# A change to a kernel

A Trainium2 kernel in raw Bass. Each change is traced through the code before it is run; then its result is given, and at the end why.

## The inputs

From the reference program:

~~~python
D_MODEL = 1024
BATCH = 1
SEQ = 256
DEPTH = 1
CHUNK = 64
N_PREV_CHUNKS = 8
HEAD_DIM = 64
N_HEADS_A = 8
REL_CLIP = 128
N_HEADS_B = 8
N_KV_B = 2
N_IDX_HEADS = 8
IDX_DIM = 64
TOPK_MAX = 256
Q_BLOCK = 128
ROPE_THETA = 500000.0
ROT_DIM = HEAD_DIM // 4
D_FF = 2816
EPS = 1e-6
WIDTH_A = N_HEADS_A * HEAD_DIM
WIDTH_B = N_HEADS_B * HEAD_DIM
WIDTH_KV_B = N_KV_B * HEAD_DIM
SPLIT_SIZES = (WIDTH_A, WIDTH_A, WIDTH_A,
               WIDTH_B, WIDTH_KV_B, WIDTH_KV_B,
               N_IDX_HEADS * IDX_DIM, IDX_DIM,
               N_IDX_HEADS,
               D_MODEL, D_MODEL)
D_IN = sum(SPLIT_SIZES)
DEPTH_2 = 4
N_MIXERS = 3
SB_HEADS = 16
SB_HEAD_DIM = D_MODEL // SB_HEADS
SB_Q_BLOCK = 128
CONV_WIDTH = 3
GLA_HEADS = 4
GLA_DK = D_MODEL // 2
GLA_DV = D_MODEL
GLA_DK_HEAD = GLA_DK // GLA_HEADS
GLA_DV_HEAD = GLA_DV // GLA_HEADS
GLA_GATE_RANK = 16
GLA_GATE_NORMALIZER = 16.0
GLA_CHUNK = 64
D_FF_2 = 4 * D_MODEL
RMS_EPS = 1e-6
_drawn_inputs = setup_inputs
def setup_inputs(seed=0):
    out = dict(first_inputs(seed))
    for name, value in second_inputs(seed + 1).items():
        if name != "x":
            out[name + "_2"] = value
    return out
def setup_inputs(seed=0):
    import zlib
    import numpy as np
    out = dict(_drawn_inputs(seed))
    spreads = {}
    factors = {'n3_g': 3.928, 'gla_b_gate_2': 3.127, 'gla_head_norm_2': 6.81}
    for name, (base, spread) in spreads.items():
        noise = np.random.default_rng([zlib.crc32(name.encode()), seed]).standard_normal(out[name].shape)
        drawn = base * np.exp(spread * noise) if base else spread * noise
        out[name] = __import__('jax').numpy.asarray(drawn.astype(out[name].dtype))
    for name, factor in factors.items():
        out[name] = (out[name] * factor).astype(out[name].dtype)
    return out
~~~

## The kernel

This version passes the check below. Parts that the changes do not touch are left out, as marked.

~~~python
from contextlib import ExitStack
import numpy as np
import concourse.bass as bass
from concourse import mybir
F32 = mybir.dt.float32
F32R = mybir.dt.float32r
I32 = mybir.dt.int32
SIGN = -2 ** 31
ALU = mybir.AluOpType
ACT = mybir.ActivationFunctionType
AX_X = mybir.AxisListType.X
P = 128
SEQ = 256
NT = SEQ // P
D = 1024
KT = D // P
BANK = 512
PANELS = 4
PART = PANELS * BANK
EPS = 1e-6
# ... lines 21 to 47 left out
def stage_list():
    st = []
    def add(kind, **kw):
# ... lines 51 to 68 left out
    for s in st:
        s.update({"n_" + k: v for k, v in run.items()})
        kind = s["kind"]
        if kind in QK_BANKS:
# ... lines 73 to 93 left out
        if kind in ("branch", "mix_gla"):
            run["y"] += 1
        if kind in ("mix_sb", "mix_conv"):
            run["xt"] += 1
        if kind in ("out", "gated", "squared"):
            run["acc"] += 1
        if kind in ("out", "branch"):
# ... lines 101 to 111 left out
        elif kind in ("gated", "squared"):
            iters, downs = (FF1_ITERS, 1) if kind == "gated" else (FF2_ITERS, 2)
# ... lines 114 to 121 left out
    for before, s in zip(st, st[1:]):
# ... lines 123 to 141 left out
    at, places = s["n_part"], {}
# ... lines 143 to 157 left out
        kind, n = s["kind"], s["n_part"]
        if kind in ("gated", "squared"):
# ... lines 160 to 218 left out
def build(nc, x_in, x_turned, w_parts, gains, first_in, const_in, suffix_in, bias_line, conv_w, gla_low, gla_up, gla_b, out):
    STAGES, TOTAL = stage_list()
    with ExitStack() as ctx:
        def sb(name, shape, dt=F32):
            return ctx.enter_context(nc.sbuf_tensor(name, shape, dt))
        def sem(name):
            return ctx.enter_context(nc.semaphore(name))
# ... lines 226 to 235 left out
        gain = sb("gain", [P, D])
# ... lines 237 to 243 left out
        stat = sb("stat", [P, 10, 6])
        gstat = sb("gstat", [P, 8, 8])
# ... lines 246 to 249 left out
        ps = ctx.enter_context(nc.psum_tensor("ps", [P, 8, BANK], F32))
        ident, gcol = first[:, 0:P], first[:, P:P + TOTAL["column"] * KT]
        Y = arena[:, 0:2048].rearrange("p (t d) -> p t d", t=NT)
        R = arena[:, 2048:3072].rearrange("p (t f) -> p t f", t=NT)
        H = [arena[:, 3072:4096].rearrange("p (t f) -> p t f", t=NT), arena[:, 0:1024].rearrange("p (t f) -> p t f", t=NT)]
        JUNK = [arena[:, 2048:3072], arena[:, 3072:4096]]
        SUM_NORM, FINAL_NORM, ROW_NORM = 0, 2, 4
        RS, NEG_RS = 7, 8
        EG = arena[:, 4096:4608].rearrange("p (t f) -> p t f", t=NT)
        BIAS = arena[:, 4608:6656].rearrange("p (h k) -> p h k", h=8)
# ... lines 260 to 311 left out
        def acc_tile(t):
            return ps[:, 2 * t:2 * t + 2, :].rearrange("p b n -> p (b n)")
# ... lines 314 to 321 left out
        gain_in = sem("gain_in")
        first_in_sem = sem("first_in")
        gcol_in = sem("gcol_in")
# ... lines 325 to 330 stand in the diff
        low_gained = sem("low_gained")
        norm_ready = sem("norm_ready")
        bank0_squared = sem("bank0_squared")
        sum_ready = sem("sum_ready")
        offset_ready = sem("offset_ready")
        var_ready = sem("var_ready")
        root_ready = sem("root_ready")
# ... lines 338 to 343 left out
        acc_ready = sem("acc_ready")
# ... lines 345 to 364 left out
        dve_step = sem("dve_step")
# ... lines 366 to 426 left out
        state_ready = sem("state_ready")
        go_ready = sem("go_ready")
        swish_ready = sem("swish_ready")
# ... lines 430 to 435 stand in the diff
            return SMALL if mix["kind"] == "mix_ab" and BANK * j == C_SMALL else BANK
        def lin_bank(j, t):
            return 4 + 2 * (j % 2) + t
# ... lines 439 to 447 left out
        def swish_half(t, half):
            return (proj[:, t, half * BANK:(half + 1) * BANK],
                    proj[:, t, 2 * D + half * BANK:2 * D + (half + 1) * BANK])
        FREED = parts_freed(STAGES)
        COLUMNS = part_columns(STAGES, PARTS)
# ... lines 453 to 458 left out
        def wait_freed(eng, n):
            name, count = FREED[n]
            eng.wait_ge({"w_used": w_used, "job_done": job_done, "acc_ready": acc_ready, "br_ready": br_ready,
                         "br_tile": br_tile}[name], count)
        def acc_bank(s, t, c):
            return 2 * NT * (s["n_acc"] - 1) + 2 * t + c + 1
# ... lines 465 to 481 left out
        class Steps:
            def __init__(self, eng, s):
                self.eng, self.s, self.n = eng, s, 0
            def mark(self, ins):
                self.n += 1
                ins.then_inc(self.s, 1)
# ... lines 488 to 494 left out
        def _(sp):
            def load_part(n):
                if n >= LOS:
                    wait_freed(sp, n - LOS)
                if n == 0:
                    sp.dma_start(X_TURNED[:, 0:2, :], x_turned[:, 0:2, :]).then_inc(x_turned_in[0], 16)
                    for kk in range(2):
                        cols = slice(kk * BANK, (kk + 1) * BANK)
                        sp.dma_start(raw[0][:, cols], w_parts[0, :, cols]).then_inc(panel_in[kk], 16)
                    sp.dma_start(X_TURNED[:, 2:4, :], x_turned[:, 2:4, :]).then_inc(x_turned_in[1], 16)
                    sp.dma_start(raw[0][:, PART // 2:PART], w_parts[0, :, PART // 2:PART]).then_inc(raw_in[0], 16)
                    sp.dma_start(X_TURNED[:, 4:KT, :], x_turned[:, 4:KT, :]).then_inc(x_turned_in[2], 16)
                    return
                if n in (1, 2):
                    sp.dma_start(raw[n][:, 0:PART // 2], w_parts[n, :, 0:PART // 2]).then_inc(half_in[n - 1], 16)
                    sp.dma_start(raw[n][:, PART // 2:PART], w_parts[n, :, PART // 2:PART]).then_inc(raw_in[n], 16)
# ... lines 511 to 513 left out
            def load_gain(q):
                if q >= 1:
                    sp.wait_ge(gain_used, q)
                sp.dma_start(gain[:], gains[q:q + 1, :].to_broadcast([P, D])).then_inc(gain_in, 16)
            def load_x(t):
                sp.dma_start(x[:, t, :], x_in[t * P:(t + 1) * P, :]).then_inc(x_tile_in[t], 16)
            def load_tables():
                sp.dma_start(const[:], const_in).then_inc(const_sem, 16)
                sp.dma_start(SUFFIX_STAGE, suffix_in).then_inc(suffix_in_sem, 16)
                for dst, src in ((cw[:], conv_w), (wlow[:], gla_low), (wup[:], gla_up), (bgate[:], gla_b)):
                    sp.dma_start(dst, src).then_inc(small_sem, 16)
            before = {}
            for index, s in enumerate(STAGES):
                if s["kind"] == "bound" and s["add"] == "rms" or s["kind"] == "mix_gla":
                    weighted = [b for b in STAGES[:index] if b["kind"] in ("gated", "squared", "lin")][-1]
# ... lines 529 to 534 left out
            for index, s in enumerate(STAGES):
                kind = s["kind"]
                if kind in WEIGHTED:
                    for n in range(s["n_part"], STAGES[index + 1]["n_part"]):
                        if n in before:
                            load_gain(before[n])
                        if n in (2, 3):
                            load_x(n - 2)
                        if n == 5:
                            load_tables()
# ... lines 545 to 557 stand in the diff
            split = [0, 0]
            nc.scalar.add_instruction(mybir.InstLoadActFuncSet(
                name=nc.get_next_instruction_name(), act_func_set_id=EXP_LN_SET, engine=mybir.EngineType.Activation))
            act.dma_start(gcol, first_in[:, P:P + TOTAL["column"] * KT]).then_inc(gcol_in, 16)
            act.dma_start(ident, first_in[:, 0:P]).then_inc(first_in_sem, 16)
            def split_hi(n, kk):
# ... lines 564 to 567 left out
                if COLUMNS[n] is None:
                    nc.scalar.activation(whi[n % HIS][:], raw[n % LOS][:], ACT.Copy).then_inc(hi_ready, 1)
                else:
# ... lines 571 to 576 left out
                    cols = slice(kk * BANK, (kk + 1) * BANK)
                    nc.scalar.activation(whi[n % HIS][:, cols], raw[n % LOS][:, cols], ACT.Copy,
                                         scale=gcol[:, COLUMNS[n] + kk:COLUMNS[n] + kk + 1]).then_inc(hi_ready, 1)
            def hi_to(end, panels=0):
                while split[0] < PARTS and (split[0], split[1]) < (end, panels):
                    split_hi(split[0], split[1])
                    split[1] += 1
                    if COLUMNS[split[0]] is None or split[1] == PANELS:
                        split[0], split[1] = split[0] + 1, 0
            def root(st, c0, c1, var):
                act.wait_ge(var_ready, var + 1)
                step(nc.scalar.activation(st[:, 2, c0:c1], st[:, 1, c0:c1], ACT.Ln))
                nc.scalar.activation(st[:, 3, c0:c1], st[:, 2, c0:c1], ACT.Exp, scale=-0.5).then_inc(root_ready, 1)
            def ffn(s, gated):
                iters, kt, it0 = s["iters"], 2 * s["downs"], NT * s["n_it"]
                act0 = s["n_gt"] if gated else s["n_sq"]
                place = ffn_parts(s)
                def hidden_hi(i, t):
                    act.wait_ge(ht_ready, it0 + NT * i + t + 1)
                    nc.scalar.activation(hhi[:, t, hidden_slots(s, i), :], ps[:, hidden_bank(s, i, t), 0:kt * P].rearrange("p (k n) -> p k n", k=kt),
                                         ACT.Copy).then_inc(hhi_ready, 1)
                def activate(i, t, between=None):
# ... lines 599 to 603 left out
                    if gated:
                        nc.scalar.activation(EG[:, t, :], ps[:, bank, 0:FF1_STEP], ACT.Exp,
                                             scale=stat[:, NEG_RS, ROW_NORM + t:ROW_NORM + t + 1]).then_inc(gexp_ready, 1)
# ... lines 607 to 609 left out
                        nc.scalar.activation(EG[:, t, :], EG[:, t, :], ACT.Ln, bias=1.0).then_inc(glog_ready, 1)
# ... lines 611 to 613 left out
                        nc.scalar.activation(EG[:, t, :], EG[:, t, :], ACT.Exp, scale=-1.0).then_inc(sig_ready, 1)
                    else:
                        nc.scalar.activation(R[:, t, :], ps[:, bank, :], ACT.Relu,
                                             scale=stat[:, RS, ROW_NORM + t:ROW_NORM + t + 1]).then_inc(relu_ready, 1)
# ... lines 618 to 620 left out
                def turned_copy(i, u):
# ... lines 622 to 624 left out
                    nc.scalar.activation(LOWER[u], turned_banks(u, 1), ACT.Copy).then_inc(tcopy_ready, 1)
                def turned_hidden_hi(i, u):
                    act.wait_ge(tsq_ready, turned_count(s, i, u))
                    wait_freed(act, place["down", i - 2][-1])
                    nc.scalar.activation(HHI_T[:, turned_slots(i, u), :, :], turned_h(i, u), ACT.Copy).then_inc(thi_ready, 1)
                first = s["n_part"]
                kind_turned = s["kind"] in TURNED_KINDS
                if s["by_panel"]:
# ... lines 633 to 640 left out
                    nc.scalar.activation(suffix[:], SUFFIX_STAGE, ACT.Copy).then_inc(suffix_ready, 1)
# ... lines 642 to 648 left out
                if kind_turned:
                    act.wait_ge(row_ps, s["n_rows"] + 1)
                    nc.scalar.activation(ROW, ps[:, 3, 0:SEQ], ACT.Copy).then_inc(row_ready, 1)
                if kind_turned and not gated:
                    for i in range(2, iters):
                        after = place["down", i - 2][-1] + 1
                        if i == 2:
                            for j, t in ((0, 0), (0, 1), (1, 0)):
                                hidden_hi(j, t)
                            hi_to(after + 1)
                            hidden_hi(1, 1)
                        else:
                            hi_to(after + 1)
# ... lines 662 to 665 left out
                        hi_to(after + 4)
                    for u in range(2):
                        turned_hidden_hi(iters - 1, u)
                if kind_turned:
                    return
                for i in range(2, iters):
                    after = place["down", i - 2][-1] + 1
                    hi_to(after + (0 if gated and i == 2 else 2 if gated else 1))
                    activate(i, 0, lambda t: hidden_hi(0 if i == 2 else i - 1, t))
                    hi_to(after + (3 if gated else 2))
                    activate(i, 1)
                    if i == 2:
                        for t in range(NT):
                            hidden_hi(1, t)
                    hi_to(after + 4)
                for t in range(NT):
                    hidden_hi(iters - 1, t)
            def lin(s):
                jobs, part0 = 2 * s["doubles"], s["n_part"]
                mix = s["woven"]
                tight = s["woven_kind"] in ("mix_ab", "mix_sb", "mix_gla")
                def evac(j, t):
                    act.wait_ge(norm_ready, s["norms"])
                    act.wait_ge(job_done, s["n_job"] + nth_job(j, t))
                    bank = lin_bank(2 if tight and j > 2 else j, t)
                    if job_width(mix, j) == SMALL:
                        pieces = ((C_KB, 0, 192), (C_KI + 64, 128, 64), (C_VB, 192, 136))
                    else:
                        pieces = ((j * BANK, 0, BANK),)
                    for column, at, width in pieces:
                        ins = nc.scalar.activation(proj[:, t, column:column + width], ps[:, bank, at:at + width], ACT.Copy,
                                                   scale=stat[:, RS, ROW_NORM + t:ROW_NORM + t + 1])
                    ins.then_inc(lin_evac if t == NT - 1 else lin_first, 1)
                if mix["kind"] == "mix_gla":
                    act.wait_ge(low_gained, 1)
                    nc.scalar.activation(WLOW_HI, WLOW_RAW, ACT.Copy).then_inc(wlow_hi_ready, 1)
                    nc.scalar.activation(WUP, wup[:], ACT.Copy).then_inc(wup_hi_ready, 1)
# ... lines 703 to 709 left out
            def turned_hi(s, t, half):
                b = 2 * t + half
                act.wait_ge(tr_ready, 4 * s["xt_tr"] + b + 1)
                nc.scalar.activation(xhi[:, 4 * half:4 * half + 4, t * P:(t + 1) * P],
                                     ps[:, b, :].rearrange("p (k n) -> p k n", k=4), ACT.Copy).then_inc(xhi_ready, 1)
            def squares(t, col):
                return nc.scalar.activation(JUNK[t], x[:, t, :], ACT.Square, scale=D ** -0.5, accum_out=stat[:, 0, col:col + 1])
            def first_bound(s, part):
                for b in range(KT // 2):
                    if b < 3:
                        act.wait_ge(x_turned_in[b], 16)
                    nc.scalar.activation(xhi[:, 2 * b:2 * b + 2, :], X_TURNED[:, 2 * b:2 * b + 2, :], ACT.Copy).then_inc(xhi_ready, 1)
# ... lines 722 to 724 left out
                for t in range(NT):
                    act.wait_ge(x_tile_in[t], 16)
                    ins = squares(t, ROW_NORM + t)
# ... lines 728 to 738 stand in the diff
                        nc.scalar.activation(JUNK[t][:, 0:BANK], ps[:, 2 * t, :], ACT.Square, scale=D ** -0.5,
                                             accum_out=stat[:, 0, c]).then_inc(bank0_squared, 1)
                        act.wait_ge(acc_ready, acc_bank(s, t, 1))
                        nc.scalar.activation(JUNK[t][:, BANK:D], ps[:, 2 * t + 1, :], ACT.Square, scale=D ** -0.5,
                                             accum_out=stat[:, 9, c]).then_inc(sum_ready, 1)
                        act.wait_ge(sum_ready, s["n_chain"] + t + 1)
                        act.wait_ge(offset_ready, NT * s["n_rms"] + t + 1)
                        step(nc.scalar.activation(stat[:, 2, c], stat[:, 9, c], ACT.Ln, bias=stat[:, 6, c]))
                        nc.scalar.activation(stat[:, 3, c], stat[:, 2, c], ACT.Exp, scale=-0.5).then_inc(root_ready, 1)
                    if s["final"]:
                        act.wait_ge(x_half, x_updates(s, t) - 2)
                        squares(t, FINAL_NORM + t).then_inc(sum_ready, 1)
                        root(stat, FINAL_NORM + t, FINAL_NORM + t + 1, s["n_var"] + t)
                    if s["turn"]:
                        hi_to(part + (4 if t == 1 else 3 if s["final"] else 2))
                        for half in range(2):
                            turned_hi(s, t, half)
                        ins = squares(t, ROW_NORM + t)
                        if t == NT - 1:
                            ins.then_inc(sum_ready, 1)
# ... lines 759 to 761 left out
            def copy_t(base, b, scale=1.0, dst=None):
                act.wait_ge(qk_tr, base + b + 1)
                d = dst if dst is not None else arena[:, b * BANK:(b + 1) * BANK]
                return nc.scalar.activation(d, ps[:, b % 4, :], ACT.Copy, scale=scale).then_inc(qk_act, 1)
            def ab_copy(b):
                act.wait_ge(qk_tr, b + 1)
                nc.scalar.activation(arena[:, b * BANK:(b + 1) * BANK], ps[:, AB_BANKS[b], :], ACT.Copy).then_inc(qk_act, 1)
            def ab_relu(p):
# ... lines 770 to 774 left out
                nc.scalar.activation(REL[p % 2], ps[:, b:b + 2, 0:SPAN], ACT.Relu, scale=0.125).then_inc(ix_relu, 1)
            def ab_exp(e):
                act.wait_ge(nmax_ready, e + 1)
                for r in range(2):
                    for t, (a, b) in enumerate(((256, 384), (0, 256))):
                        c = 2 * t + r
                        ins = nc.scalar.activation(PAIR[e % 4][:, r, a:b], PAIR[e % 4][:, r, a:b], ACT.Exp, scale=-1.0,
                                                   bias=unit_stat[:, 0, e % 4, c:c + 1],
                                                   accum_out=unit_stat[:, 1, e % 4, c:c + 1])
                ins.then_inc(p_exp, 1)
            def ab_turned(e):
                act.wait_ge(ptr_ready, e + 1)
                nc.scalar.activation(PAIR[e % 4], ps[:, 2:4, 0:SPAN], ACT.Copy).then_inc(pt_ready, 1)
            def ab_o_hi(e):
                act.wait_ge(pv_ready, e + 1)
                nc.scalar.activation(OHI[:, e, :], ps[:, 6 + e % 2, 0:SEQ], ACT.Copy).then_inc(o_hi_ready, 1)
            def ab_gate(s, step_of, of_b, t):
# ... lines 792 to 797 left out
                else:
                    nc.scalar.activation(g, g, ACT.Exp, scale=-1.0).then_inc(gate_b_ready if of_b else gate_a_ready, 1)
# ... lines 800 to 910 left out
            def sb_o_hi(s, b):
                act.wait_ge(sbpv_ready, 8 * s["n_sb"] + 2 * b + 2)
                nc.scalar.activation(xhi[:, 2 * b:2 * b + 2, :], ps[:, mixed_bank(b), :].rearrange("p (k n) -> p k n", k=2),
                                     ACT.Copy).then_inc(xhi_ready, 1)
# ... lines 915 to 963 left out
            def conv_copy(s, b):
                act.wait_ge(qk_tr, s["n_qk"] + b + 1)
                nc.scalar.activation(HT[:, 2 * b:2 * b + 2, 2:258], ps[:, b, :].rearrange("p (k n) -> p k n", k=2),
                                     ACT.Copy).then_inc(qk_act, 1)
            def conv_tap(s, pair):
# ... lines 969 to 972 left out
                for k in (2 * pair, 2 * pair + 1):
                    nc.scalar.activation(AC[:, k, :], HT[:, k, 0:256], ACT.Copy, scale=cw[:, k, 0:1]).then_inc(tap0_ready, 1)
            def conv_hi(b):
                act.wait_ge(conv_ready, b + 1)
                nc.scalar.activation(xhi[:, 2 * b:2 * b + 2, :], AC[:, 2 * b:2 * b + 2, :], ACT.Copy).then_inc(xhi_ready, 1)
# ... lines 978 to 1006 left out
            def gla_gates():
# ... lines 1008 to 1010 left out
                nc.scalar.activation(GL, GL, ACT.Ln, bias=1.0).then_inc(gl_ready, 1)
            def gla_decays():
# ... lines 1013 to 1015 left out
                nc.scalar.activation(Q_SLOTS[:, :, 2, :], Q_SLOTS[:, :, 2, :], ACT.Exp, scale=1.0 / 16.0).then_inc(gx_ready, 1)
                act.wait_ge(gdiff_ready, 2)
                nc.scalar.activation(GKS, GKS, ACT.Exp, scale=1.0 / 16.0).then_inc(gx_ready, 1)
                act.wait_ge(gdiff_ready, 3)
                nc.scalar.activation(GQX, GQX, ACT.Exp, scale=1.0 / 16.0).then_inc(gx_ready, 1)
            def gla_keys_copy():
                act.wait_ge(kn_ps, 1)
                act.wait_ge(qk_scaled, 1)
                nc.scalar.activation(GKN, ps[:, 0, :], ACT.Copy).then_inc(kn_sb, 1)
            def gla_swish(s, t, half):
# ... lines 1026 to 1030 left out
                nc.scalar.activation(e, e, ACT.Exp, scale=-1.0).then_inc(swish_ready, 1)
            def gla_squares(t):
                act.wait_ge(go_ready, t + 1)
                for h in range(4):
                    ins = nc.scalar.activation(SQUARES, acc_tile(t)[:, h * 256:(h + 1) * 256], ACT.Square, scale=256.0 ** -0.5,
                                               accum_out=gstat[:, 0, 4 * t + h:4 * t + h + 1])
                    if h < 3:
                        step(ins)
                ins.then_inc(sum_ready, 1)
            def gla_root(s, t):
                root(gstat, 4 * t, 4 * t + 4, s["n_var"] + t)
            def gla_lin(s, part0, evac):
                act.wait_ge(low_ready, 1)
                nc.scalar.activation(LOW_ROW, ps[0:96, 1, 0:SEQ], ACT.Copy)
                nc.scalar.activation(LOW, ps[0:96, 0, SEQ:2 * SEQ], ACT.Copy).then_inc(rms_row, 1)
                hi_to(part0 + 8, 1)
                act.wait_ge(low_scaled, 1)
                nc.scalar.activation(LOW_SPLIT, LOW, ACT.Copy).then_inc(low_hi_ready, 1)
# ... lines 1049 to 1055 left out
                gla_decays()
                hi_to(part0 + 11)
                evac(3, 0)
                for a in range(4):
                    act.wait_ge(gdiff_ready, 4 + a)
                    nc.scalar.activation(GK[a], GK[a], ACT.Exp, scale=1.0 / 16.0).then_inc(gx_ready, 1)
                evac(3, 1)
                hi_to(part0 + 12)
                evac(4, 0)
                gla_keys_copy()
                hi_to(part0 + 13)
                gla_swish(s, 0, 0)
                hi_to(part0 + 14)
                evac(4, 1)
                gla_swish(s, 1, 0)
                hi_to(part0 + 15)
                gla_squares(0)
                gla_root(s, 0)
                evac(5, 0)
                gla_swish(s, 0, 1)
                gla_squares(1)
                turned_hi(s["then"], 0, 0)
                evac(5, 1)
            def mix_gla(s, part0):
                turned_hi(s["then"], 0, 1)
                hi_to(part0 + 4)
                gla_swish(s, 1, 1)
                gla_root(s, 1)
                for half in range(2):
                    turned_hi(s["then"], 1, half)
            for index, s in enumerate(STAGES):
                kind = s["kind"]
                if kind == "bound":
                    bound(s, STAGES[index + 1]["n_part"])
                elif kind == "gated":
                    ffn(s, True)
                elif kind == "squared":
# ... lines 1093 to 1106 left out
        def _(dve):
            step = Steps(dve, dve_step)
            split = [0, 0]
            def split_lo(n, kk):
# ... lines 1111 to 1114 left out
                else:
                    cols = slice(kk * BANK, (kk + 1) * BANK)
# ... lines 1117 to 1121 left out
            def lo_to(end, panels=0):
                while split[0] < PARTS and (split[0], split[1]) < (end, panels):
                    split_lo(split[0], split[1])
                    split[1] += 1
                    if COLUMNS[split[0]] is None or split[1] == PANELS:
                        split[0], split[1] = split[0] + 1, 0
            def mean_square(st, c0, c1, chain):
                dve.wait_ge(sum_ready, chain + 1)
                nc.vector.tensor_scalar(st[:, 1, c0:c1], st[:, 0, c0:c1], EPS, None, ALU.add).then_inc(var_ready, 1)
            def newton(st, c0, c1, chain):
                dve.wait_ge(root_ready, chain + 1)
                step(nc.vector.tensor_tensor(st[:, 4, c0:c1], st[:, 3, c0:c1], st[:, 3, c0:c1], ALU.mult))
                step(nc.vector.tensor_tensor(st[:, 5, c0:c1], st[:, 4, c0:c1], st[:, 1, c0:c1], ALU.mult))
                step(nc.vector.tensor_scalar(st[:, 6, c0:c1], st[:, 5, c0:c1], -0.5, 1.5, ALU.mult, ALU.add))
                step(nc.vector.tensor_tensor(st[:, RS, c0:c1], st[:, 6, c0:c1], st[:, 3, c0:c1], ALU.mult))
            def wait_gain(q):
                dve.wait_ge(gain_in, 16 * (q + 1))
            def turned_lo_half(s, t, half):
                dve.wait_ge(xhi_ready, 4 * s["xt"] + 2 * t + half + 1)
                part = (slice(None), slice(4 * half, 4 * half + 4), slice(t * P, (t + 1) * P))
# ... lines 1142 to 1146 left out
            def first_bound(s, part):
# ... lines 1148 to 1152 left out
                lo_to(part + 3)
                c = slice(ROW_NORM, ROW_NORM + NT)
                mean_square(stat, ROW_NORM, ROW_NORM + NT, s["n_chain"])
# ... lines 1156 to 1161 stand in the diff
                    first_bound(s, part)
                    return
                def halves(update):
# ... lines 1165 to 1170 stand in the diff
                                                              in1=x[:, t, cols], op0=ALU.mult, op1=ALU.add)
                    def plus_normed_sum(cols, half):
                        return nc.vector.scalar_tensor_tensor(out=x[:, t, cols], in0=Y[:, t, cols],
                                                              scalar=stat[:, 4, SUM_NORM + t:SUM_NORM + t + 1],
                                                              in1=x[:, t, cols], op0=ALU.mult, op1=ALU.add)
                    def normed(cols, half):
                        return nc.vector.scalar_tensor_tensor(out=x[:, t, cols], in0=x[:, t, cols],
                                                              scalar=stat[:, RS, FINAL_NORM + t:FINAL_NORM + t + 1],
                                                              in1=gain[:, cols], op0=ALU.mult, op1=ALU.mult)
                    def gained(half):
                        cols = slice(half * BANK, (half + 1) * BANK)
                        return nc.vector.scalar_tensor_tensor(out=Y[:, t, cols], in0=ps[:, 2 * t + half, :], scalar=-0.5,
                                                              in1=gain[:, cols], op0=ALU.mult, op1=ALU.mult)
                    if s["add"] == "rms":
                        c = slice(SUM_NORM + t, SUM_NORM + t + 1)
                        wait_gain(q)
                        dve.wait_ge(bank0_squared, NT * s["n_rms"] + t + 1)
                        nc.vector.tensor_scalar(stat[:, 6, c], stat[:, 0, c], EPS, None, ALU.add).then_inc(offset_ready, 1)
                        step.mark(gained(0))
                        dve.wait_ge(offset_ready, NT * s["n_rms"] + t + 1)
                        dve.wait_ge(sum_ready, chain + 1)
                        if t < NT - 1:
                            step.mark(gained(1))
                        else:
                            gained(1).then_inc(gain_used, 1)
                        step(nc.vector.tensor_tensor(stat[:, 1, c], stat[:, 9, c], stat[:, 6, c], ALU.add))
                        dve.wait_ge(root_ready, chain + 1)
# ... lines 1198 to 1207 left out
                    if s["final"]:
# ... lines 1209 to 1212 left out
                        dve.wait_ge(x_half, x_updates(s, t) - 2)
# ... lines 1214 to 1221 left out
                if s["turn"]:
# ... lines 1223 to 1226 left out
                    nc.vector.tensor_scalar(stat[:, NEG_RS, c], stat[:, RS, c], -1.0, None, ALU.mult).then_inc(norm_ready, 1)
            def ffn(s, gated):
                iters, kt, it0, gt0 = s["iters"], 2 * s["downs"], NT * s["n_it"], s["n_gt"]
                place = ffn_parts(s)
                def hidden_lo(i, t):
                    dve.wait_ge(hhi_ready, it0 + NT * i + t + 1)
                    part = (slice(None), t, hidden_slots(s, i), slice(None))
                    nc.vector.tensor_tensor(hlo[part], ps[:, hidden_bank(s, i, t), 0:kt * P].rearrange("p (k n) -> p k n", k=kt),
                                            hhi[part].bitcast(F32), ALU.subtract).then_inc(hlo_ready, 1)
# ... lines 1236 to 1247 left out
                def turned_sum(i, u):
                    dve.wait_ge(tcopy_ready, turned_count(s, i, u))
                    nc.vector.tensor_tensor(LOWER[u], turned_banks(u, 0), LOWER[u], ALU.add).then_inc(tsum_ready, 1)
# ... lines 1251 to 1267 left out
                if kind_turned and not gated:
                    lo_to(first + 8)
                    for i in range(2, iters):
                        after = place["down", i - 2][-1] + 1
# ... lines 1272 to 1308 left out
                for i in range(2, iters):
                    after = place["down", i - 2][-1] + 1
                    lo_to(after + (0 if gated and i == 2 else 2 if gated else 1))
                    for t in range(NT):
                        hidden_lo(0 if i == 2 else i - 1, t)
                    gate(i, 0)
                    lo_to(after + (3 if gated else 2))
                    gate(i, 1)
                    if i == 2:
                        for t in range(NT):
                            hidden_lo(1, t)
                    lo_to(after + 4)
                for t in range(NT):
                    hidden_lo(iters - 1, t)
            def lin(s):
                jobs, part0 = 2 * s["doubles"], s["n_part"]
                mix = s["woven"]
                if mix["kind"] == "mix_gla":
                    dve.wait_ge(wlow_hi_ready, 1)
                    nc.vector.tensor_tensor(WLOW_LO, WLOW_RAW, WLOW_HI.bitcast(F32), ALU.subtract).then_inc(wlow_lo_ready, 1)
                    dve.wait_ge(wup_hi_ready, 1)
# ... lines 1330 to 1333 left out
            def copy_t(base, b, scale=1.0, dst=None):
                dve.wait_ge(qk_tr, base + b + 1)
                d = dst if dst is not None else arena[:, b * BANK:(b + 1) * BANK]
                if scale == 1.0:
                    nc.vector.tensor_copy(d, ps[:, b % 4, :]).then_inc(qk_dve, 1)
                else:
                    nc.vector.tensor_scalar(d, ps[:, b % 4, :], scale, None, ALU.mult).then_inc(qk_dve, 1)
# ... lines 1341 to 1380 left out
            def ab_biased(e):
# ... lines 1382 to 1386 left out
                if e < 4:
                    bias = BIAS[:, 2 * e:2 * e + 2, :]
                    nc.vector.scalar_tensor_tensor(out=PAIR[e % 4][:, :, 0:256], in0=ps[:, 0:2, 0:256], scalar=-0.125,
                                                   in1=bias[:, :, 255::-1], op0=ALU.mult, op1=ALU.subtract)
                    nc.vector.scalar_tensor_tensor(out=PAIR[e % 4][:, :, 256:384], in0=ps[:, 0:2, 256:384], scalar=-0.125,
                                                   in1=bias[:, :, 127::-1], op0=ALU.mult, op1=ALU.subtract).then_inc(biased, 1)
# ... lines 1393 to 1418 left out
            def branch_sum(t, half):
                step.wait()
                cols = slice(half * BANK, (half + 1) * BANK)
# ... lines 1422 to 1638 left out
            def gla_decays():
# ... lines 1640 to 1643 left out
                nc.vector.tensor_tensor(Q_SLOTS[:, :, 2, :], CHUNKS[:, :, 3, :], last[:, :, 2, :].to_broadcast([P, 4, 64]),
                                        ALU.add).then_inc(gdiff_ready, 1)
# ... lines 1646 to 1649 left out
                nc.vector.tensor_tensor(K_SLOTS[:, :, 1, :], K_SLOTS[:, :, 0, :], last[:, :, 1, :].to_broadcast([P, 4, 64]),
                                        ALU.add).then_inc(gdiff_ready, 1)
# ... lines 1652 to 1671 left out
            def gla_normed(t, half):
                for h in (2 * half, 2 * half + 1):
                    ins = nc.vector.scalar_tensor_tensor(
                        out=Y[:, t, h * 256:(h + 1) * 256], in0=acc_tile(t)[:, h * 256:(h + 1) * 256],
                        scalar=gstat[:, RS, 4 * t + h:4 * t + h + 1], in1=gain[:, h * 256:(h + 1) * 256],
                        op0=ALU.mult, op1=ALU.mult)
                    if (t, h) != (NT - 1, 3):
                        step.mark(ins)
                if (t, half) == (NT - 1, 1):
                    ins.then_inc(gain_used, 1)
            def gla_swished(s, t, half):
                if (t, half) == (NT - 1, 1):
                    dve.wait_ge(gain_used, s["n_gain"] + 1)
                else:
                    step.wait()
                dve.wait_ge(swish_done, (1, 3, 2, 4)[2 * t + half])
                cols = slice(half * BANK, (half + 1) * BANK)
                nc.vector.tensor_tensor(Y[:, t, cols], Y[:, t, cols], swish_half(t, half)[0], ALU.mult).then_inc(y_ready, 1)
# ... lines 1690 to 1725 left out
            def mix_gla(s, part0):
                turn = s["then"]
                lo_to(part0 + 3)
                wait_gain(s["n_gain"])
                gla_norm(s, 0)
                gla_normed(0, 0)
                gla_swished(s, 0, 0)
                gla_normed(0, 1)
                turned_lo_half(turn, 0, 0)
                gla_swished(s, 0, 1)
                dve.wait_ge(sum_ready, s["n_chain"] + 2)
                mean_square(gstat, 4, 8, s["n_chain"] + 1)
                turned_lo_half(turn, 0, 1)
                lo_to(part0 + 4)
                newton(gstat, 4, 8, s["n_chain"] + 1)
                for half in range(2):
                    gla_normed(1, half)
                for half in range(2):
                    gla_swished(s, 1, half)
                for half in range(2):
                    turned_lo_half(turn, 1, half)
            for index, s in enumerate(STAGES):
                kind = s["kind"]
                if kind == "bound":
                    bound(s, STAGES[index + 1]["n_part"])
                elif kind == "gated":
                    ffn(s, True)
                elif kind == "squared":
# ... lines 1754 to 1767 left out
        def _(pool):
# ... lines 1769 to 1774 left out
            def squared(s):
# ... lines 1776 to 1787 left out
            def mix_ab(s):
                for t in range(NT):
# ... lines 1790 to 1796 left out
                    nc.gpsimd.tensor_tensor(v[:, :, 0:16], ROPE_A, ROPE_B, ALU.add).then_inc(rope_done, 1)
# ... lines 1798 to 1811 left out
            def mix_gla(s):
# ... lines 1813 to 1825 left out
                for i, (t, half) in enumerate(((0, 0), (1, 0), (0, 1), (1, 1))):
                    pool.wait_ge(swish_ready, i + 1)
                    e, g = swish_half(t, half)
# ... lines 1829 to 1835 stand in the diff
                elif kind == "mix_sb":
                    mix_sb(s)
                elif kind == "mix_conv":
                    for half in range(2):
                        cols = slice(half * BANK, (half + 1) * BANK)
                        for t in range(NT):
                            pool.wait_ge(lin_evac if t == NT - 1 else lin_first, s["n_lin"] - 3 + half)
                            nc.gpsimd.tensor_tensor(proj[:, t, cols], proj[:, t, cols], proj[:, t, D + half * BANK:D + (half + 1) * BANK],
# ... lines 1844 to 1847 left out
        def _(pe):
# ... lines 1849 to 1913 left out
            def ffn(s, gated):
                iters, downs, it0 = s["iters"], s["downs"], NT * s["n_it"]
# ... lines 1916 to 1971 left out
                def down_block(i, j, kk, t, c, first):
# ... lines 1973 to 1976 left out
                    if last:
                        ins.then_inc(acc_ready, 1)
# ... lines 1979 to 2448 left out
            def conv_out(s, mix):
                n0, nxt = s["n_part"], s["turn_next"]
                def rows(t, c, ks):
                    for k in ks:
# ... lines 2453 to 2464 left out
                        if k == KT - 1:
                            ins.then_inc(acc_ready, 1)
# ... lines 2467 to 2528 left out
            def gla_update(s):
                pe.wait_ge(kn_sb, 1)
                pe.wait_ge(qk_act, s["n_qka"] + 2)
                pe.wait_ge(qk_dve, s["n_qkd"] + 2)
                pe.wait_ge(lin_first, s["n_lin"] - 2)
                for h in range(4):
                    ins = nc.tensor.matmul(ps[:, 2 + h // 2, (h % 2) * 256:(h % 2 + 1) * 256], GKN[:, h * P:(h + 1) * P],
                                           proj[:, 0, D + h * 256:D + (h + 1) * 256], start=True, stop=True)
                ins.then_inc(upd_ready, 1)
# ... lines 2538 to 2547 left out
            def gla_from_state():
                for h in range(4):
                    ins = nc.tensor.matmul(acc_tile(1)[:, h * 256:(h + 1) * 256], GQI[:, h * 256 + 64:h * 256 + 192],
                                           STATE[:, h * 256:(h + 1) * 256], start=False, stop=(h % 2 == 1))
                ins.then_inc(go_ready, 1)
            def gla_between(s, j, t, k):
# ... lines 2554 to 2561 left out
                elif at == (2, 1, 7):
                    gla_turn(s, 2)
                    gla_turn(s, 3)
                elif at == (4, 0, 7):
                    gla_cross()
                elif at == (4, 1, 0):
                    gla_keys_turn(s)
                elif at == (4, 1, 3):
                    gla_diagonal(0)
                elif at == (4, 1, 4):
                    gla_diagonal(1)
                elif at == (4, 1, 5):
                    gla_diagonal(2)
                    gla_update(s)
                elif at == (4, 1, 7):
                    gla_diagonal(3)
                elif at == (5, 0, 3):
                    gla_within(s, 0)
                elif at == (5, 0, 5):
                    gla_within(s, 1)
                elif at == (5, 0, 7):
                    gla_from_state()
                elif at == (5, 1, 5):
                    turn_half(s["then"], 0, 0)
            def gla_out(s, mix):
                n0, nxt, turn = s["n_part"], s["turn_next"], mix["then"]
                def rows(t, c, ks):
                    for k in ks:
                        n = n0 + 2 * c + k // 4
                        if t == 0 and k % 4 == 0:
# ... lines 2592 to 2603 left out
                        if k == KT - 1:
                            ins.then_inc(acc_ready, 1)
# ... lines 2606 to 2647 left out
        both = np.concatenate([gate.reshape(D, FF1_ITERS, 1, FF1_STEP), up.reshape(D, FF1_ITERS, 1, FF1_STEP)], 2)
# ... lines 2649 to 2697 left out
~~~

## The check

Each version is built for the chip and then run in the instruction-level simulator with its race detector on. The run must end, and the outputs must be finite and agree with the reference within bounds. A version can fail by a data race, a semaphore race, a deadlock, NaN or inf, wrong values, a read of memory that it has not written, or a refusal by the build. The simulator fills memory that was never written with NaN and refuses most reads of bytes that still belong to an earlier tile.

## Change 1, to the kernel above

~~~diff
--- before.py
+++ after.py
@@ -325,6 +325,9 @@
         x_turned_in = [sem("x_turned_in0"), sem("x_turned_in1"), sem("x_turned_in2")]
         panel_in = [sem("panel_in0"), sem("panel_in1")]
         warm_ready = sem("warm_ready")
+        scale_ready = sem("scale_ready")
+        last_scaled = sem("last_scaled")
+        last_summed = sem("last_summed")
         half_in = [sem("half_in1"), sem("half_in2")]
         gain_used = sem("gain_used")
         x_half = sem("x_half")
@@ -430,6 +433,8 @@
         swish_done = sem("swish_done")
         out_done = sem("out_done")
         GAINS, PARTS = TOTAL["gain"], TOTAL["part"]
+        RIGHT = slice(768, D)
+        LAST_PIECES = (slice(0, 384), slice(384, 768))
         def up_bank(i, t):
             return (6 if i == 1 else 4) + t
         def job_width(mix, j):
@@ -545,13 +550,13 @@
                         load_part(n)
                 elif kind == "store":
                     sp.wait_ge(x_half, s["n_x"] - s["last_updates"] * (NT - 1))
-                    for t in range(NT):
-                        for half in range(2):
-                            cols = slice(half * BANK, (half + 1) * BANK)
-                            if t == NT - 1:
-                                sp.wait_ge(x_half, s["n_x"] - 1 + half)
-                            sp.dma_start(out[t * P:(t + 1) * P, cols], x[:, t, cols]).then_inc(out_done, 16)
-                    sp.wait_ge(out_done, 32 * NT)
+                    for half in range(2):
+                        cols = slice(half * BANK, (half + 1) * BANK)
+                        sp.dma_start(out[0:P, cols], x[:, 0, cols]).then_inc(out_done, 16)
+                    for half, cols in enumerate(LAST_PIECES):
+                        sp.wait_ge(x_half, s["n_x"] - 1 + half)
+                        sp.dma_start(out[P:2 * P, cols], x[:, 1, cols]).then_inc(out_done, 16)
+                    sp.wait_ge(out_done, 32 * NT + 16)
         @block.scalar
         def _(act):
             step = Steps(act, act_step)
@@ -728,11 +733,30 @@
                     hi_to(part + 3, t)
                 ins.then_inc(sum_ready, 1)
                 root(stat, ROW_NORM, ROW_NORM + NT, s["n_var"])
+            def last_tile(s):
+                t, c = NT - 1, slice(SUM_NORM + NT - 1, SUM_NORM + NT)
+                act.wait_ge(acc_ready, acc_bank(s, t, 0))
+                nc.scalar.activation(JUNK[t][:, 0:BANK], ps[:, 2 * t, :], ACT.Square, scale=D ** -0.5,
+                                     accum_out=stat[:, 0, c]).then_inc(bank0_squared, 1)
+                act.wait_ge(acc_ready, acc_bank(s, t, 1))
+                nc.scalar.activation(JUNK[t][:, BANK:D], ps[:, 2 * t + 1, :], ACT.Square, scale=D ** -0.5,
+                                     accum_out=stat[:, 9, c]).then_inc(sum_ready, 1)
+                act.wait_ge(sum_ready, s["n_chain"] + t + 1)
+                act.wait_ge(offset_ready, NT * s["n_rms"] + t + 1)
+                step(nc.scalar.activation(stat[:, 2, c], stat[:, 9, c], ACT.Ln, bias=stat[:, 6, c]))
+                nc.scalar.activation(stat[:, 3, c], stat[:, 2, c], ACT.Exp, scale=-0.5).then_inc(root_ready, 1)
+                act.wait_ge(scale_ready, 1)
+                nc.scalar.activation(Y[:, t, RIGHT], Y[:, t, RIGHT], ACT.Copy, scale=stat[:, 4, c]).then_inc(last_scaled, 1)
+                act.wait_ge(last_summed, 1)
+                act.dma_start(out[t * P:(t + 1) * P, RIGHT], x[:, t, RIGHT]).then_inc(out_done, 16)
             def bound(s, part):
                 if s["add"] is None:
                     first_bound(s, part)
                     return
                 for t in range(NT):
+                    if s["then"]["kind"] == "store" and t == NT - 1:
+                        last_tile(s)
+                        continue
                     if s["add"] == "rms":
                         c = slice(SUM_NORM + t, SUM_NORM + t + 1)
                         act.wait_ge(acc_ready, acc_bank(s, t, 0))
@@ -1156,6 +1180,29 @@
                 lo_to(part + 3, 1)
                 newton(stat, ROW_NORM, ROW_NORM + NT, s["n_chain"])
                 nc.vector.tensor_scalar(stat[:, NEG_RS, c], stat[:, RS, c], -1.0, None, ALU.mult).then_inc(norm_ready, 1)
+            def last_tile(s, chain):
+                t, c = NT - 1, slice(SUM_NORM + NT - 1, SUM_NORM + NT)
+                def gained(cols):
+                    step.mark(nc.vector.scalar_tensor_tensor(out=Y[:, t, cols], in0=acc_tile(t)[:, cols], scalar=-0.5,
+                                                             in1=gain[:, cols], op0=ALU.mult, op1=ALU.mult))
+                dve.wait_ge(acc_ready, acc_bank(s, t, 0))
+                gained(slice(0, BANK))
+                dve.wait_ge(bank0_squared, NT * s["n_rms"] + t + 1)
+                nc.vector.tensor_scalar(stat[:, 6, c], stat[:, 0, c], EPS, None, ALU.add).then_inc(offset_ready, 1)
+                dve.wait_ge(acc_ready, acc_bank(s, t, 1))
+                gained(slice(BANK, D))
+                dve.wait_ge(offset_ready, NT * s["n_rms"] + t + 1)
+                dve.wait_ge(sum_ready, chain + 1)
+                step(nc.vector.tensor_tensor(stat[:, 1, c], stat[:, 9, c], stat[:, 6, c], ALU.add))
+                dve.wait_ge(root_ready, chain + 1)
+                step(nc.vector.scalar_tensor_tensor(out=stat[:, 5, c], in0=stat[:, 3, c], scalar=stat[:, 1, c],
+                                                    in1=stat[:, 3, c], op0=ALU.mult, op1=ALU.mult))
+                nc.vector.scalar_tensor_tensor(out=stat[:, 4, c], in0=stat[:, 5, c], scalar=-3.0,
+                                               in1=stat[:, 3, c], op0=ALU.add, op1=ALU.mult).then_inc(scale_ready, 1)
+                dve.wait_ge(scale_ready, 1)
+                for cols in LAST_PIECES:
+                    nc.vector.scalar_tensor_tensor(out=x[:, t, cols], in0=Y[:, t, cols], scalar=stat[:, 4, c],
+                                                   in1=x[:, t, cols], op0=ALU.mult, op1=ALU.add).then_inc(x_half, 1)
             def bound(s, part):
                 chain, q = s["n_chain"], s["n_gain"]
                 if s["add"] is None:
@@ -1165,6 +1212,9 @@
                     for half in range(2):
                         update(slice(half * BANK, (half + 1) * BANK), half).then_inc(x_half, 1)
                 for t in range(NT):
+                    if s["then"]["kind"] == "store" and t == NT - 1:
+                        last_tile(s, chain)
+                        continue
                     def plus_scaled_sum(cols, half):
                         dve.wait_ge(acc_ready, acc_bank(s, t, half))
                         return nc.vector.scalar_tensor_tensor(out=x[:, t, cols], in0=acc_tile(t)[:, cols], scalar=s["add"],
@@ -1829,7 +1879,11 @@
                     nc.gpsimd.tensor_tensor(e, e, g, ALU.mult).then_inc(swish_done, 1)
             for s in STAGES:
                 kind = s["kind"]
-                if kind == "squared":
+                if kind == "store":
+                    pool.wait_ge(last_scaled, 1)
+                    nc.gpsimd.tensor_tensor(x[:, NT - 1, RIGHT], Y[:, NT - 1, RIGHT], x[:, NT - 1, RIGHT], ALU.add
+                                            ).then_inc(last_summed, 1)
+                elif kind == "squared":
                     squared(s)
                 elif kind == "mix_ab":
                     mix_ab(s)
~~~

### Trace

1. Hunks in order.
 - Semaphores `scale_ready`, `last_scaled` and `last_summed` are added.
 - `RIGHT` is columns 768:1024. `LAST_PIECES` is 0:384 and 384:768.
 - The SP store sends tile 0 in two halves and tile 1 in two pieces, then waits `out_done` for 80.
 - ACT gets `last_tile`: squares of banks 2 and 3, Ln, Exp, a scaled copy of `Y[:, 1, RIGHT]`, and a DMA of `out`.
 - ACT `bound` diverts to it when `then` is the store and t = 1.
 - DVE gets `last_tile`: `Y`, stat rows 1, 4, 5 and 6, and `x` tile 1.
 - DVE `bound` diverts likewise.
 - Pool gets a `store` branch adding `Y` and `x` on `RIGHT`.

2. Store counts. Do the increments meet the waits? SP issues 2 DMAs for tile 0 and 2 for tile 1, and ACT issues 1, so 5 × 16 = 80. The wait is `32 * NT + 16` = 64 + 16 = 80. It needs every increment, so sharing the semaphore between two issuing engines leaves no partial reading. `x_half` still gets two increments for tile 1, from the two `LAST_PIECES` updates on DVE. The SP waits are n_x - 1 and then n_x, piece by piece. Columns 0:384, 384:768 and 768:1024 cover the row once, so this closes.

3. Arithmetic. Is the shorter Newton form the same number? Row 5 is r·v·r with r in row 3 and v in row 1. Row 4 is (r²v − 3)·r. `Y` carries −0.5·sum·gain, so Y times row 4 is 0.5·r·(3 − v·r²)·sum·gain, the Newton step for the inverse root. v is row 9 + row 6, with EPS already in row 6. ACT takes Ln of row 9 with bias row 6, the same v. The values agree.

4. Who writes what the right part reads? `Y[:, 1, 768:1024]` is written by `gained(slice(BANK, D))`, which is marked on `dve_step`. The following `step(...)` calls precede the instruction that increments `scale_ready`; the body of the call is left out, but its use through the passing code is as a mark followed by a wait on the engine's count. ACT waits `scale_ready` ≥ 1 and reads row 4 and `Y`. Pool waits `last_scaled`, reads `Y` and `x`, and increments `last_summed`. ACT waits that and sends its DMA. DVE meanwhile touches `x` and `Y` only below column 768. GpSimd has SBUF operands only. Each edge is a semaphore on the producing instruction or on a later one of the same engine, so no gap appears here.

5. Can the engines wait in a circle? ACT: acc bank 0, `bank0_squared`, acc bank 1, `sum_ready`, `offset_ready`, `root_ready`, `scale_ready`, `last_summed`. DVE: acc bank 0, `bank0_squared`, increment `offset_ready`, acc bank 1, `sum_ready`, `root_ready`, increment `scale_ready`. Every wait is fed by the matmuls or by an earlier instruction of ACT, DVE or Pool, and no cycle forms.

6. Gain. `last_tile` on DVE has no `wait_gain`, while tile 0 ran `wait_gain(q)` on the same queue just before. In `last_tile`, where `gained` is marked on `dve_step` instead, the omitted `gain_used` increment would serve only a later `load_gain`, and a store follows this stage. That closes.

7. PSUM reads, with t = 1. ACT runs `act.wait_ge(acc_ready, acc_bank(s, t, 0))` and then Square on `ps[:, 2 * t, :]`, which is bank 2, all 128 partitions, 512 columns. DVE runs `dve.wait_ge(acc_ready, acc_bank(s, t, 0))` and then `gained(slice(0, BANK))`, whose `in0=acc_tile(t)[:, cols]` is also bank 2, all partitions. Both are released by the same matmul increment. Is there any edge between them? The DVE wait `dve.wait_ge(bank0_squared, ...)` comes after `gained(slice(0, BANK))`, so it does not hold it. ACT waits on nothing from DVE before its Square. No edge exists in either direction.

8. Are two reads harmless? The Trainium skill's PSUM page states that a ScalarE read and a VectorE read of one bank and quadrant at the same time raise `PSUM_COLLISION`, and that the readers mostly get wrong data. The former path, still used for tile 0, honours this: `dve.wait_ge(bank0_squared, ...)` precedes `gained(0)`, and `sum_ready` precedes `gained(1)`. The diff moves both consumers ahead of those waits for tile 1.

9. Second bank. After `acc_ready` for bank 1, ACT squares `ps[:, 2 * t + 1, :]`, bank 3, and increments `sum_ready` at its end. DVE waits the same `acc_ready` and runs `gained(slice(BANK, D))` on bank 3 before `dve.wait_ge(sum_ready, chain + 1)`. The intervening DVE waits are on `bank0_squared`, not on the bank 3 square. The same unordered pair occurs again.

10. Could timing keep them apart? For bank 2 both engines are freed by one increment, unless one is still busy with tile 0; nothing in the code fixes that. Each access streams 512 columns, so a shared release overlaps for most of its length. For bank 3 the separation again depends only on engine backlog, with no semaphore between the reads. An overlap is thus unguarded twice.

11. Neighbouring accesses. `JUNK[1]` is arena 3072:4096 and `Y` tile 1 is arena 1024:2048, so the squares' output does not meet `Y`. Row 6 is read by ACT after `offset_ready`, and row 3 by DVE after `root_ready`. Each DVE instruction takes one PSUM input at most; `gain` is SBUF. These are legal.

12. Weighing. Arithmetic, counts, store coverage and the ACT–Pool–DMA hand-off close. What remains is steps 7 to 9: ACT and DVE read banks 2 and 3 with no ordering, in a design that elsewhere for these same reads put a semaphore between them. The forecast is a PSUM bank conflict between the Square and the first `gained` of the last tile, reported as an unordered access, before any later effect. The reservation is that both are reads, so the report depends on the detector treating the bank as the conflicting resource.

Verdict before the run: it fails with a data race (chance of passing: 19 in 100).

### Result

The version failed with a data race.

~~~text
PsumBankConflict: PSUM bank conflict (core 0): Activation READ(ps) and the earlier DVE READ(ps) both use PSUM bank 2, partitions 0-31, and nothing orders them: the earlier instruction is DVE instruction #1655 and engine Activation is only synchronized with DVE instructions through #1647.
Prior Instruction I-8255 : DVE TensorScalarPtr wait:S[acc_ready]>=43 out=[dt.float32@arena_set+1024:[[6656, 128], [1, 512]]] in=[dt.float32@ps_set+1024:[[4096, 128], [1, 512]], -0.5, dt.float32@gain_set:[[1024, 128], [1, 512]]] op0=AluOpType.mult reverse0=False op1=AluOpType.mult reverse1=False apply_transpose=False is_tensor_scalar_addr=False is_scalar_tensor_tensor=True is_tensor_tensor_scan=False negate_second_output=False  update:S[dve_step]++1
Current Instruction I-4817 : ACT Activation wait:S[acc_ready]>=43 out=[dt.float32@arena_set+3072:[[6656, 128], [1, 512]], dt.float32@stat_set+1:[[60, 128], [1, 1]]] in=[dt.float32@ps_set+1024:[[4096, 128], [1, 512]], 0, 0.03125, 0] func=ActivationFunctionType.Square  update:S[bank0_squared]++1
~~~

## Trying a fix

Step 7 found it: both instructions wait only `acc_ready` >= 43, and Activation knows DVE through #1647, short of #1655, on bank 2. Step 9's bank 3 pair needs the same cure: each `gained` behind its Square's semaphore, as tile 0 has it.

~~~diff
--- before.py
+++ after.py
@@ -1187,11 +1187,11 @@
                                                              in1=gain[:, cols], op0=ALU.mult, op1=ALU.mult))
                 dve.wait_ge(acc_ready, acc_bank(s, t, 0))
-                gained(slice(0, BANK))
                 dve.wait_ge(bank0_squared, NT * s["n_rms"] + t + 1)
                 nc.vector.tensor_scalar(stat[:, 6, c], stat[:, 0, c], EPS, None, ALU.add).then_inc(offset_ready, 1)
+                gained(slice(0, BANK))
                 dve.wait_ge(acc_ready, acc_bank(s, t, 1))
-                gained(slice(BANK, D))
                 dve.wait_ge(offset_ready, NT * s["n_rms"] + t + 1)
                 dve.wait_ge(sum_ready, chain + 1)
+                gained(slice(BANK, D))
                 step(nc.vector.tensor_tensor(stat[:, 1, c], stat[:, 9, c], stat[:, 6, c], ALU.add))
                 dve.wait_ge(root_ready, chain + 1)
~~~

`bank0_squared` now orders the bank 2 reads and `sum_ready` the bank 3 reads. ACT needs only `offset_ready` from DVE before Ln, and that increment needs neither `gained`, so no circle forms. Both marks still precede the first `step`, and no count changes. The remaining risk is a fault the first one hid in the new ACT, Pool and store hand-off, whose earlier users of `x` and `Y` stand partly in left-out lines. That risk looks small. Chance of passing: 86 in 100.

The patched version passed the check.

The run confirms that the ordered version passes the check; the patched version was not run on a chip. The patch cures the fault: each `gained` starts after its Square has completed. It gives up the overlap of each Square with its `gained` on the last tile, and keeps the three-way split, the shorter Newton form and the store hand-off. The bank 3 move was not tested alone, so the run does not prove it separately.

## Why change 1 failed

The Trainium skill's PSUM page supplies the rule: two engines that access one bank and quadrant at the same time collide, a ScalarE read with a VectorE read included. Before the change, `dve.wait_ge(bank0_squared, ...)` stood before `gained(0)` and `dve.wait_ge(sum_ready, chain + 1)` before `gained(1)`. That page measured the error and mostly wrong data for readers that overlap, so a chip would be harmed where the streams overlap (not run).

The trace in hindsight. The forecast was right, for the right cause. Steps 7 and 8 decided it, and both hold.

The result settles the reservation in step 12: the checker does treat two reads of one bank and quadrant by different engines, with nothing ordering them, as a conflict.

Step 9's second pair, in bank 3, was not reached by the failing run. The failing code leaves it unordered too; the patched version has no such unordered pair, since the `sum_ready` wait precedes that read. That wait counts the last tile's increment only if `chain` is one above `s["n_chain"]` by then; the lines that advance it are left out, and the passing run bears it out.

Step 4 rested on the left-out body of the `step(...)` call, and step 6 on the printed `wait_gain(q)` of tile 0.

To carry over. When a change moves a PSUM read earlier to gain overlap, check whether another engine can access the same bank and quadrant with nothing ordering the two accesses, because on trn2 two reads collide as well.
